# A change to a kernel

A Trainium2 kernel in Tile. Each change is traced through the code before it is run; then its result is given, and at the end why.

## The reference

~~~python
import jax, jax.numpy as jnp
from jax import lax
import numpy as np
D_MODEL = 1024
BATCH = 1
SEQ = 2048
DEPTH = 1
N_META = 16
BLOCK = 128
PAD = BLOCK - N_META
HEAD_DIM = 64
SB_HEADS = 8
SB_WIDTH = SB_HEADS * HEAD_DIM
SWA_Q_HEADS = 16
SWA_KV_HEADS = 2
SWA_GROUP = SWA_Q_HEADS // SWA_KV_HEADS
SWA_WIDTH = SWA_Q_HEADS * HEAD_DIM
SWA_KV_WIDTH = SWA_KV_HEADS * HEAD_DIM
WINDOW = 128
ROPE_THETA = 10000.0
RMS_EPS = 1e-6
SPLITS = (SB_WIDTH, SB_WIDTH, SB_WIDTH, SWA_WIDTH, SWA_KV_WIDTH, SWA_KV_WIDTH, SB_WIDTH, SWA_WIDTH, D_MODEL, D_MODEL)
IN_COLS = sum(SPLITS)
kernel_name = "hybrid_stickbreak_swa_sink_gated"
def rms_norm(x, g):
    xf = x.astype(jnp.float32)
    y = xf * lax.rsqrt(jnp.mean(xf * xf, axis=-1, keepdims=True) + RMS_EPS)
    return (y * g.astype(jnp.float32)).astype(x.dtype)
def rope(x, pos):
    half = HEAD_DIM // 2
    inv = ROPE_THETA ** (-jnp.arange(half, dtype=jnp.float32) / half)
    ang = pos.astype(jnp.float32)[:, None] * inv[None, :]
    cos = jnp.cos(ang)[None, :, None, :]
    sin = jnp.sin(ang)[None, :, None, :]
    x1 = x[..., :half].astype(jnp.float32)
    x2 = x[..., half:].astype(jnp.float32)
    out = jnp.concatenate([x1 * cos - x2 * sin, x2 * cos + x1 * sin], axis=-1)
    return out.astype(x.dtype)
def stick_breaking_attention(q, k, v, valid):
    B, L, H, d = q.shape
    scale = d ** -0.5
    outs = []
    for blk in range(L // BLOCK):
        q0 = blk * BLOCK
        end = q0 + BLOCK
        z = jnp.einsum('bqhd,bkhd->bhqk', q[:, q0:end], k[:, :end],
                       preferred_element_type=jnp.float32) * scale
        t = q0 + jnp.arange(BLOCK)
        s = jnp.arange(end)
        mask = (s[None, :] < t[:, None]) & valid[None, :end]
        log_beta = jax.nn.log_sigmoid(z)
        log_1m = jnp.where(mask, log_beta - z, 0.0)
        rev = lax.cumsum(log_1m, axis=3, reverse=True)
        suffix = jnp.concatenate([rev[..., 1:], jnp.zeros_like(rev[..., :1])], axis=-1)
        w = jnp.where(mask, jnp.exp(log_beta + suffix), 0.0)
        outs.append(jnp.einsum('bhqk,bkhd->bqhd', w.astype(v.dtype), v[:, :end]))
    return jnp.concatenate(outs, axis=1)
def sliding_window_sink_attention(q, k, v, sinks, valid):
    B, L, Hq, d = q.shape
    nb = L // BLOCK
    scale = d ** -0.5
    qb = q.reshape(B, nb, BLOCK, SWA_KV_HEADS, SWA_GROUP, d)
    def band(t):
        tb = t.reshape(B, nb, BLOCK, SWA_KV_HEADS, d)
        prev = jnp.pad(tb[:, :-1], ((0, 0), (1, 0), (0, 0), (0, 0), (0, 0)))
        return jnp.concatenate([prev, tb], axis=2)
    kb, vb = band(k), band(v)
    vblk = valid.reshape(nb, BLOCK)
    kvalid = jnp.concatenate([jnp.pad(vblk[:-1], ((1, 0), (0, 0)), constant_values=False), vblk], axis=1)
    scores = jnp.einsum('bnqhgd,bnkhd->bnhgqk', qb, kb,
                        preferred_element_type=jnp.float32) * scale
    diff = (BLOCK + jnp.arange(BLOCK))[:, None] - jnp.arange(2 * BLOCK)[None, :]
    mask = ((diff >= 0) & (diff < WINDOW))[None] & kvalid[:, None, :]
    scores = jnp.where(mask[None, :, None, None], scores, -jnp.inf)
    sink = sinks.astype(jnp.float32).reshape(SWA_KV_HEADS, SWA_GROUP)[None, None, :, :, None, None]
    sink = jnp.broadcast_to(sink, scores.shape[:-1] + (1,))
    probs = jax.nn.softmax(jnp.concatenate([scores, sink], axis=-1), axis=-1)[..., :-1]
    o = jnp.einsum('bnhgqk,bnkhd->bnqhgd', probs.astype(v.dtype), vb)
    return o.reshape(B, L, Hq * d)
def setup_inputs(seed: int = 0) -> dict:
    key = jax.random.key(seed)
    ks = jax.random.split(key, 10)
    f32 = jnp.float32
    x = jax.random.normal(ks[0], (BATCH, SEQ, D_MODEL), f32)
    meta_tokens = jax.random.normal(ks[1], (N_META, D_MODEL), f32)
    norm_gain = 1.0 + 0.02 * jax.random.normal(ks[2], (DEPTH, D_MODEL), f32)
    w_in = jax.random.normal(ks[3], (DEPTH, D_MODEL, IN_COLS), f32) * D_MODEL ** -0.5
    w_branch_sb = jax.random.normal(ks[4], (DEPTH, SB_WIDTH, D_MODEL), f32) * SB_WIDTH ** -0.5
    w_branch_swa = jax.random.normal(ks[5], (DEPTH, SWA_WIDTH, D_MODEL), f32) * SWA_WIDTH ** -0.5
    w_out = jax.random.normal(ks[6], (DEPTH, D_MODEL, D_MODEL), f32) * D_MODEL ** -0.5
    attn_sinks = jax.random.normal(ks[7], (DEPTH, SWA_Q_HEADS), f32)
    final_norm_gain = 1.0 + 0.02 * jax.random.normal(ks[8], (D_MODEL,), f32)
    return {"x": x, "meta_tokens": meta_tokens, "norm_gain": norm_gain, "w_in": w_in,
            "w_branch_sb": w_branch_sb, "w_branch_swa": w_branch_swa, "w_out": w_out,
            "attn_sinks": attn_sinks, "final_norm_gain": final_norm_gain}
def reference(x, meta_tokens, norm_gain, w_in, w_branch_sb, w_branch_swa, w_out, attn_sinks, final_norm_gain):
    B = x.shape[0]
    meta = jnp.broadcast_to(meta_tokens[None].astype(x.dtype), (B, N_META, D_MODEL))
    pad = jnp.zeros((B, PAD, D_MODEL), x.dtype)
    h = jnp.concatenate([pad, meta, x], axis=1)
    L = h.shape[1]
    idx = jnp.arange(L)
    valid = idx >= PAD
    pos = idx - PAD
    offsets = [int(o) for o in np.cumsum(SPLITS)[:-1]]
    for l in range(DEPTH):
        xn = rms_norm(h, norm_gain[l])
        proj = xn @ w_in[l]
        sb_q, sb_k, sb_v, sw_q, sw_k, sw_v, sb_z, sw_z, g_sb, g_sw = jnp.split(proj, offsets, axis=-1)
        o_sb = stick_breaking_attention(sb_q.reshape(B, L, SB_HEADS, HEAD_DIM),
                                        sb_k.reshape(B, L, SB_HEADS, HEAD_DIM),
                                        sb_v.reshape(B, L, SB_HEADS, HEAD_DIM), valid).reshape(B, L, SB_WIDTH)
        q = rope(sw_q.reshape(B, L, SWA_Q_HEADS, HEAD_DIM), pos)
        k = rope(sw_k.reshape(B, L, SWA_KV_HEADS, HEAD_DIM), pos)
        o_sw = sliding_window_sink_attention(q, k, sw_v.reshape(B, L, SWA_KV_HEADS, HEAD_DIM),
                                             attn_sinks[l], valid)
        y_sb = (o_sb * jax.nn.silu(sb_z)) @ w_branch_sb[l]
        y_sw = (o_sw * jax.nn.silu(sw_z)) @ w_branch_swa[l]
        merged = jax.nn.sigmoid(g_sb) * y_sb + jax.nn.sigmoid(g_sw) * y_sw
        h = h + merged @ w_out[l]
    return rms_norm(h, final_norm_gain)[:, BLOCK:]
_drawn_inputs = setup_inputs
def setup_inputs(seed=0):
    import zlib
    import numpy as np
    out = dict(_drawn_inputs(seed))
    spreads = {}
    factors = {'meta_tokens': 4.942, 'norm_gain': 8.0, 'attn_sinks': 8.0, 'final_norm_gain': 3.0}
    for name, (base, spread) in spreads.items():
        noise = np.random.default_rng([zlib.crc32(name.encode()), seed]).standard_normal(out[name].shape)
        drawn = base * np.exp(spread * noise) if base else spread * noise
        out[name] = __import__('jax').numpy.asarray(drawn.astype(out[name].dtype))
    for name, factor in factors.items():
        out[name] = (out[name] * factor).astype(out[name].dtype)
    return out
~~~

## The kernel

This version passes the check below. Parts that the changes do not touch are left out, as marked.

~~~python
from contextlib import ExitStack
import concourse.bass as bass
import concourse.tile as tile
from concourse import mybir
from concourse._compat import with_exitstack
F32 = mybir.dt.float32
F32R = mybir.dt.float32r
I32 = mybir.dt.int32
AF = mybir.ActivationFunctionType
ALU = mybir.AluOpType
AX = mybir.AxisListType
PSUM = bass.MemoryType.PSUM
DRAM = bass.MemoryType.DRAM
P = 128
D = 1024
KT = D // P
SEQ = 2048
NM = 16
GT = 512
RW = GT + NM
NB = SEQ // P
EPS = 1e-6
LT = (6, 5)
XS = 4
QB = 4
MID = 3
XP = (3, 7)
HS = True
SR = (1.05, 1.05)
ULAG = 3
AB = 6
QW = 6.0
SB = 4
FAST = 16
IDLE = 13
PLAIN = 2
C_SBQ, C_SBK, C_SBV, C_SWQ, C_SWK, C_SWV, C_SBZ, C_SWZ, C_GSB, C_GSW = (
    0, 512, 1024, 1536, 2560, 2688, 2816, 3328, 4352, 5376)
def f32(ap):
    return ap.bitcast(F32)
@with_exitstack
def tile_kernel(ctx, tc, x, xt, meta, metat, gain, w_in, w_sb, w_sw, w_out, sinks, fgain,
                cost, sint, ident_c, sel_c, out):
    nc = tc.nc
    V, A, G, T = nc.vector, nc.scalar, nc.gpsimd, nc.tensor
    def DMA(dst, src):
        return nc.sync.dma_start(*(t.bitcast(F32) if t.dtype == F32R else t for t in (dst, src)))
    ctx.enter_context(tc.manual_schedule(engines={mybir.EngineType.PE}))
    cp = ctx.enter_context(tc.tile_pool(name="const", bufs=1, side="left"))
    dp = ctx.enter_context(tc.tile_pool(name="dram", bufs=1, space=DRAM))
    pp = ctx.enter_context(tc.tile_pool(name="ps", bufs=1, space=PSUM))
    def ps(tag):
        return pp.tile([P, 512], F32, tag=tag, name="ps_" + tag, bufs={"g": 2, "z": 2, "t": 2, "o": 2}[tag])
    gn = cp.tile([P, KT], F32, name="gn")
    A.dma_start(gn, gain)
    A.preload_act_table_set("natural_log_exp_and_others")
    skb = cp.tile([P, 16], F32, name="skb")
    vn = cp.tile([P, 4], F32, name="vn")
    vf = cp.tile([P, 4, 8], F32, name="vf")
    vfirst = [cp.tile([P, 4, 8], F32, name=f"vf{a}") for a in range(2)]
    cp.tile([P, 88], F32, name="pad")
    ident = cp.tile([P, P], F32, name="ident")
    def late_consts(sel):
        for i in range(2):
            DMA(sel[:, i, :], sel_c)
        DMA(skb, sinks.to_broadcast([P, 16]))
    vm = cp.tile([P, 4, 2, P], F32R, name="vm")
    wm = [cp.tile([P, GT], F32R, name=f"wm{i}") for i in range(2)]
    mx = cp.tile([P, KT, 48], F32R, name="mx")
    G.memset(f32(mx), 0.0)
    idle = ps("o")
    for i in range(IDLE):
        T.matmul(idle[:, :8 * 48], lhsT=mx.rearrange("p k t -> p (k t)")[:, :P], rhs=mx.rearrange("p k t -> p (k t)"), start=True, stop=True)
    for t in (*(f32(w) for w in wm), *vfirst):
        G.memset(t, 0.0)
    def dram(name, shape, dt=F32):
        return dp.tile(shape, dt, tag=name, name=name)
    qd = [[dram(f"qd{p}_{g}", [2, P, GT], F32R) for g in range(4)] for p in range(4)]
    kd = [[dram(f"kd{p}_{g}", [2, P, GT + (NM if g == 3 else 0)], F32R) for g in range(4)] for p in range(4)]
    vd = [[dram(f"vd{p}_{g}", [2, P, 4, P], F32R) for g in range(4)] for p in range(4)]
    zs = [[dram(f"zs{p}_{g}", [P, GT]) for g in range(4)] for p in range(4)]
    zw = [[dram(f"zw{p}_{g}", [P, GT]) for g in range(4)] for p in range(8)]
    gs = [[dram(f"gs{p}_{g}", [P, GT]) for g in range(4)] for p in range(8)]
    gw = [[dram(f"gw{p}_{g}", [P, GT]) for g in range(4)] for p in range(8)]
    od = [[dram(f"od{p}_{g}", [2, P, GT]) for g in range(4)] for p in range(4)]
    ow = [[dram(f"ow{p}_{g}", [P, GT]) for g in range(4)] for p in range(8)]
    ksv = dram("ksv", [P, 4, P], F32R)
    msd = [dram(f"msd{p}", [NM, P]) for p in range(2)]
    vsv = dram("vsv", [P, 2 * P], F32R)
    vsplit, hsplit = [False], [True]
    def split(h, l, src):
        if hsplit[0]:
            A.copy(h, src)
        else:
            G.tensor_scalar(h, src, 1.0, 1.0, op0=ALU.mult, op1=ALU.mult)
        if vsplit[0]:
            V.tensor_tensor(l, src, f32(h), op=ALU.subtract)
            return
        for k in range(0, l.shape[1], 2):
            c = slice(k, k + 2)
            G.tensor_tensor(l[:, c], src[:, c], f32(h[:, c]), op=ALU.subtract)
    def evac_split(h, l, acc, scale=1.0):
        A.activation(h, acc, AF.Copy, scale=scale)
        V.scalar_tensor_tensor(l, acc, scale, f32(h), op0=ALU.mult, op1=ALU.subtract)
    def rsqrt(r, ssq, pool, mid=lambda: None, t=None):
        V.tensor_scalar(ssq, ssq, 1.0 / D, EPS, op0=ALU.mult, op1=ALU.add)
        A.activation(r, ssq, AF.Ln)
        A.activation(r, r, AF.Exp, scale=-0.5)
        mid()
        if t is None:
            t = pool.tile([P, 4], F32, tag="nwt", name="nwt", bufs=2)[:r.shape[0], :r.shape[1]]
        V.tensor_tensor(t, r, r, op=ALU.mult)
        V.tensor_tensor(t, t, ssq, op=ALU.mult)
        V.tensor_scalar(t, t, -0.5, 1.5, op0=ALU.mult, op1=ALU.add)
        V.tensor_tensor(r, r, t, op=ALU.mult)
    clock = [0.0]
    def weave(main, side, ratio, credit=0.0):
# ... lines 118 to 267 left out
    def branch_by_pairs(groups, blk, ahead, part, bank, new, gate_of, before, during, early):
# ... lines 269 to 295 left out
        rest = lambda: None
        for c in (0, 4):
# ... lines 298 to 302 left out
            rest()
# ... lines 304 to 354 left out
            rest = lambda d=b + 1, z=zb, w=w[1]: close(d, z, w)
        return rest
    def finish(ringl, blk, away, blocks, ahead):
# ... lines 358 to 508 left out
        for half, groups in enumerate(halves):
            part, merged, wo = {}, {}, {}
            def out_weights(k, ch, later=None):
                raw = small("a", AB)
                loaded[0] = DMA(raw, w_out[0, k * P:(k + 1) * P, ch * GT:(ch + 1) * GT]).ins
                ring = ringl if k < ((0, 2), (1, 3))[half][ch] else ringr
# ... lines 515 to 537 left out
            def fetch_away(keys, ring):
                with tc.issue_after(loaded[0]) if half else ExitStack():
# ... lines 540 to 558 left out
            def before(n):
# ... lines 560 to 562 left out
                if n == 0:
                    more_gates(2)
                    if half == 0:
                        fetch_away(sorted(away)[:1], ringr)
                    got["low2"] = load_low(3)
                    if half == 0:
# ... lines 569 to 605 left out
            def during(n):
                if half and n == 0:
                    late_splits(("b22", 2), ("b22", 3))
                if half and n == 4:
                    outputs_left.pop()()
                if n in (1, 2, 3):
                    keys = sorted(away)
                    if half:
                        keys = [(t, k) for t in ("t3", "t4") for k in range(HK)]
                    a, b = ((0, 3, 5, 7), (0, 2, 4, 8))[half][n - 1:n + 1]
                    late_splits(*keys[a:b])
                elif n in (4, 5, 6, 7 + half):
                    other_branch((4, 5, 6, 7 + half).index(n), groups[0], ringr)
                elif n in (9, 11, 12, 13):
                    other_branch((9, 11, 12, 13).index(n), groups[1], ringl)
            in_r = {(d, ga) for d in ((0, 2, 3, 4, 6), (0, 2, 3))[half]} | {(2, gb)}
            new = lambda d, g: (ringr if (d, g) in in_r else ringl)(F32)
            if half == 0:
                hand.enter_context(tc.manual_schedule(engines={mybir.EngineType.Activation, mybir.EngineType.DVE}))
            rest = [branch_by_pairs(groups, blk, ahead, part, bank, new, gate_of, before, during, half == 1)]
            before(14)
            if half == 0:
# ... lines 628 to 631 left out
            for d, g in [(d, g) for ds in ([0, 1], *([d] for d in range(2, 8))) for g in groups for d in ds]:
# ... lines 633 to 636 left out
                for f in rest:
                    f()
                rest = []
# ... lines 640 to 654 left out
            side = next_half(*halves[1]) if half == 0 else iter(())
            for g in groups:
                for t0 in range(0, 4, 2):
# ... lines 658 to 671 left out
                    end = (half, g, t0) == (1, groups[1], 2)
                    final = (half, g, t0) == (0, groups[1], 2)
# ... lines 674 to 718 left out
                    if half and (g, t0) == (groups[0], 0):
# ... lines 720 to 959 left out
    def window(half, groups, sp):
# ... lines 961 to 970 left out
        if half == 0:
# ... lines 972 to 1013 left out
        def sw_v():
            def use(g, acc, ms):
                n = g - groups[0]
                rows = to_rows(acc, vv[:, 4 * n:4 * n + 4, :, 0:64], vv[:, 4 * n:4 * n + 4, :, 64:128])
                def later():
# ... lines 1019 to 1021 left out
                    if half == 0 and n == 0:
# ... lines 1023 to 1042 left out
        def scores(s, g, i, st):
# ... lines 1044 to 1046 left out
            edge = half == 0 and blk == 7
# ... lines 1048 to 1299 left out
    def combined(ga, gb, pool, short, firsts, thirds):
# ... lines 1301 to 1303 left out
        def steps():
            rest = lambda: None
            for k, s in enumerate(firsts):
# ... lines 1307 to 1309 left out
                rest()
# ... lines 1311 to 1316 left out
                def rest(k=k, w=w):
                    V.tensor_tensor(t4[1][:, k, :], w, f32(t4[0][:, k, :]), op=ALU.subtract)
                yield
            rest()
# ... lines 1321 to 1344 left out
            V.tensor_tensor(s2[1], r2, f32(s2[0]), op=ALU.subtract)
        V.tensor_tensor(r4, a12, r2, op=ALU.subtract)
        if begin:
            A.copy(s4[0], r4)
        for (h, l), r in ((s2, r2), (s1, r1), (s3, r3), (s4, r4)):
            if not begin:
                A.copy(h, r)
            if r is not r2 or not begin:
                V.tensor_tensor(l, r, f32(h), op=ALU.subtract)
        (h1, l1), (h2, l2) = whole
        out.extend([(h1[:, :HK, :], l1[:, :HK, :]), (h1[:, HK:, :], l1[:, HK:, :]), (h2[:, HK:, :], l2[:, HK:, :]),
                    s1, s2, s3, s4])
    def sums_ahead(gs_, rs, short):
        ssqs = [sums() for _ in gs_]
        todo = [(g, ssq, i, f) for g, ssq in zip(gs_, ssqs) for i in range(4) for f in range(2)]
        while todo:
            for g, ssq, i, f in todo[:4]:
                t = ring_x()
                DMA(t, x[g * GT + i * P:g * GT + (i + 1) * P, f * GT:(f + 1) * GT])
                A.activation(t, t, AF.Square, accum_out=ssq[:, f, i:i + 1])
            del todo[:4]
            yield
        t, u = (short()[:, :8] for _ in range(2))
        for n, ssq in enumerate(ssqs):
            V.tensor_tensor(t[:, 4 * n:4 * n + 4], ssq[:, 0], ssq[:, 1], op=ALU.add)
        rsqrt(rs, t, tp, t=u)
    def gate_pairs(ga, gb, pairs, pool, sums_x, nxt, ordered, along, between):
        t1, t2, t3, t4 = sums_x[:4]
        b11, b21 = ((xh[ga][:, j:j + HK, :], xl[ga][:, j:j + HK, :]) for j in (0, HK))
        b22 = xh[gb][:, HK:, :], xl[gb][:, HK:, :]
        banks = iter(range(1 << 30))
        def product(a, b):
            acc = ps("gzt"[next(banks) % 3])
            (wh, wl), (h, l) = a, b
            for k in range(HK):
                T.matmul(acc, lhsT=wh[:, k, :], rhs=h[:, k, :], start=k == 0, stop=False)
                T.matmul(acc, lhsT=wh[:, k, :], rhs=l[:, k, :], start=False, stop=False)
                T.matmul(acc, lhsT=wl[:, k, :], rhs=h[:, k, :], start=False, stop=k == HK - 1)
            return acc
        def add(t, acc, u):
            V.tensor_tensor(t, acc, u, op=ALU.add)
        def gate_out(dst, t, silu):
            if silu:
                e = tmp()
                A.activation(e, t, AF.Sigmoid)
                V.tensor_tensor(t, t, e, op=ALU.mult)
            else:
                A.activation(t, t, AF.Sigmoid)
            DMA(dst, t)
        for n, ((_, cdst, csilu), (_, ddst, dsilu)) in enumerate(pairs):
            a11, a12, a22, s1, s2, s3, s4 = nxt
            end = n + 1 == len(pairs)
            if n and not end:
                nxt = []
                drain(pair_weights(pairs[n + 1][0][0], pairs[n + 1][1][0], pool, nxt))
            p, u, v, w = (tmp() for _ in range(4))
            A.copy(p, product(a11, b11))
            more = product(a12, b21)
            add(u, product(s2, t2), p)
            add(p, more, p)
            if not n:
                nxt = []
                ordered()
                drain(pair_weights(pairs[1][0][0], pairs[1][1][0], pool, nxt))
            gate_out(cdst[ga], p, csilu)
            next(along, None)
            if end:
                between()
            p3 = product(s4, b22)
            p4 = product(a22, t4)
            p5 = product(s1, t1)
            add(v, p5, u)
            add(v, p3, v)
            gate_out(cdst[gb], v, csilu)
            add(u, product(s3, t3), u)
            add(w, p5, u)
            gate_out(ddst[gb], w, dsilu)
            add(u, p4, u)
            gate_out(ddst[ga], u, dsilu)
    sbt = [lambda p=p, f=f: f(p) for f, p in ((sb_k, 0), (sb_k, 1), (sb_q, 0), (sb_v, 0), (sb_v, 1), (sb_q, 1),
                                              (sb_k, 2), (sb_v, 2), (sb_q, 2), (sb_k, 3), (sb_v, 3), (sb_q, 3))]
    sbz, swz, gsb, gsw = ([(c + p * P, dst[p], dst in (zs, zw)) for p in range(len(dst))]
                          for c, dst in ((C_SBZ, zs), (C_SWZ, zw), (C_GSB, gs), (C_GSW, gw)))
    specs = (gsb + gsw[:6] + swz + sbz + gsw[6:], gsb[:4] + swz + gsb[4:] + gsw + sbz)
    halves = ([2, 3], [0, 1])
    g0, g1 = halves[0]
    hand = ExitStack()
    hand.enter_context(tc.manual_schedule(engines={mybir.EngineType.DVE}))
    queue = ExitStack()
    queue.enter_context(tc.manual_schedule(engines={mybir.EngineType.SP}))
    with (tc.tile_pool(name="start", bufs=1, side="left") as bp,
          tc.manual_schedule(engines={mybir.EngineType.Activation})):
        hsplit[0] = vsplit[0] = True
        raws, accs, ms = [], {}, [None] * 3
        def unscaled(g, k, t, fetch=True):
            if fetch:
                DMA(t, xt[g, k])
            uh, ul = xh["u", g][:, k, :], xl["u", g][:, k, :]
            A.activation(uh, t, AF.Copy, scale=gn[:, k:k + 1])
            V.scalar_tensor_tensor(ul, t, gn[:, k:k + 1], f32(uh), op0=ALU.mult, op1=ALU.subtract)
        def wide(g, i):
            t = bp.tile([P, D], F32, tag="row0", name="row0", bufs=3)
            DMA(t, x[g * GT + i * P:g * GT + (i + 1) * P, :])
            return t
        def square(t, ssq, i, f=0):
            A.activation(t, t, AF.Square, accum_out=ssq[:, f, i:i + 1])
        def products(g, n, tag):
            accs[g, n] = ps(tag)
            drain(gemm(accs[g, n], ts[n][0], ("u", g), low_last=(g, n) == (g0, 0)))
        def meta_product(n):
            pm = ps("o")
            gemm_meta(pm, ts[n][0])
            ms[n] = meta_sum(pm)
        def scaled(g, n, rb):
            t = tmp()
            V.tensor_tensor(t, accs[g, n], rb, op=ALU.mult)
            return t
        def in_turns(*gens):
            live = list(gens)
            while live:
                live = [i for i in live if next(i, i) is not i]
        ssq0, ssq1 = sums(), sums()
        for t in (ssq0, ssq1):
            V.memset(t, 0.0)
        second = []
        def by_halves(wh, wl, raw):
            a, b = slice(0, KT // 2), slice(KT // 2, KT)
            A.copy(wh[:, a], raw[:, a])
            V.tensor_tensor(wl[:, a], raw[:, a], f32(wh[:, a]), op=ALU.subtract)
            def rest():
                A.copy(wh[:, b], raw[:, b])
                G.tensor_tensor(wl[:, b], raw[:, b], f32(wh[:, b]), op=ALU.subtract)
            second.append(rest)
        def in_parts(wh, wl, raw):
            for c in (slice(0, KT // 2), slice(KT // 2, KT)):
                A.copy(wh[:, c], raw[:, c])
                V.tensor_tensor(wl[:, c], raw[:, c], f32(wh[:, c]), op=ALU.subtract)
        raw = wp.tile([P, KT, P], F32, tag="raw", name="raw", bufs=2)
        raws.extend(bp.tile([P, GT], F32, tag="raw0", name="raw0", bufs=KT) for k in range(KT))
        DMA(raw[:, :KT // 2], w_in[C_SBK // P][:, :KT // 2])
        DMA(raws[0], xt[g0, 0])
        DMA(raw[:, KT // 2:], w_in[C_SBK // P][:, KT // 2:])
        ready[C_SBK] = weights(C_SBK, raw=raw, split=by_halves)
        ts = [sbt[0]()]
        x_tiles(("u", g0), 1)
        for k in range(KT):
            unscaled(g0, k, raws[k], k > 0)
            if k == 1:
                second[0]()
        ready[C_SBQ] = weights(C_SBQ, split=in_parts)
        ts.append(sbt[2]())
        DMA(ident, ident_c)
        ssm = squares(meta, NM, 1)
        ts.append(sbt[1]())
        products(g0, 0, "g")
        products(g0, 1, "g")
        metas = prep_meta(scales(ssm, NM, 1))
        next(metas)
        def blocks(g):
            r = slice(g * GT + 3 * P, (g + 1) * GT)
            ts = [(wide(g, i), i, 0) for i in range(3)] + [(ring_x(), 3, f) for f in range(2)]
            for t, i, f in ts[3:]:
                DMA(t, x[r, f * GT:(f + 1) * GT])
            return ts
        for t, i, f in blocks(g0):
            square(t, ssq0, i, f)
        drain(metas)
# ... lines 1512 to 1561 left out
        for n in range(3):
            ts[n][1](g0, outs[g0, n], ms[n])
        for n in range(3):
            outs[g1, n] = scaled(g1, n, rb1)
        for n in range(3):
            ts[n][1](g1, outs[g1, n], None)
        spare[0] = False
        for k in range(0, KT, 2):
            in_turns(*(normal(g1, j, new[j], rb1) for j in (k, k + 1)))
            if k == 0:
                for j in (6, 7):
                    new.append(ring_x())
                    DMA(new[j], xt[g1, j])
                for n in (0, 2):
                    DMA(msd[n // 2], ms[n])
    held = pending[:]
    del pending[:]
    for half, groups in enumerate(halves):
        gts = [lambda spec=spec: gate(*spec) for spec in specs[half]]
        with tc.tile_pool(name=f"swa{half}", bufs=1, side="left") as sp:
            m = half == 0
            begun = []
            few = 2 if m else 3
            vsplit[0] = True
            if not m:
                ts = [mk() for mk in sbt[:3]]
                rs = rs1
            if not m:
                prep(groups[1], rs)
                drain(by_group(ts, groups[:1]), by_group(ts, groups[1:]))
            sw_k, sw_v, sw_q, attend, ending, sel = window(half, groups, sp)
            if m:
                late_consts(sel)
                for j, t in put_off:
                    DMA(j, t)
                put_off = None
                queue.close()
            q = [[lambda p=p: sw_q(p) for p in (2 * s, 2 * s + 1)] for s in range(4)]
            steps = [(s, g) for s in range(4) for g in groups]
            if m:
                (wk, use_k, _), (wv, use_v, _), (wq, use_q, _) = sw_k(), sw_v(), sw_q(0)
                hold[0] = True
                drain(col_tile(wk, g0, use_k), col_tile(wv, g0, use_v), col_tile(wq, g0, use_q, bank="z"))
                flush(waiting)
                drain(lagged(col_tile(wk, g1, use_k, True, "o", "t")))
                hold[0] = False
                meta_k = pending[:]
                del pending[:]
                drain(col_tile(wv, g1, use_v, True, "z", "t"))
                pending.append(lambda: flush(waiting))
                back = tp.tile([P, GT], F32, tag="rb", name="back", bufs=1)
                for i in range(2):
                    sums_back.append(back[:NM, i * P:(i + 1) * P])
                    DMA(sums_back[i], msd[i])
                hand.close()
                vsplit[0] = False
                drain(tiles_by_tile(q[0][1:], groups[:1]))
                vsplit[0] = True
                late.extend(meta_k)
                pending.append(lambda: pending.extend(held))
            else:
                for mk, gs_ in ((sw_k, groups), (sw_v, groups), *((f, groups[:1]) for f in q[0])):
                    w, use, _ = mk()
                    for g in gs_:
                        drain(lagged(col_tile(w, g, use, bank=("g", "z")[len(begun) % 2])))
                        begun.append(g)
            drain(tiles_by_tile(sbt[3:4], groups, m))
            main = chain(*[chain(tiles_by_tile(q[s], [g]), tiles_by_tile(sbt[3 + j:4 + j], groups, m))
                           for j, (s, g) in enumerate(steps) if j], tiles_by_tile([sbt[11], *gts[:few]], groups, m))
            side = attend()
            weave(main, side, 4 * 2.15 / 20.8 * SR[half])
            ending.append(1)
            drain(side)
            flush_all()
        mid = ExitStack()
        if half == 0:
            tt = mid.enter_context(tc.tile_pool(name="mid", bufs=1, side="left"))
            short = lambda: tt.tile([P, GT], F32, tag="tt", name="tt", bufs=3)
            early = first_sums(*groups, short)
        with tc.tile_pool(name=f"sb{half}", bufs=1, side="left") as bp:
            hsplit[0] = vsplit[0] = False
            side = stick(groups, bp)
            drain(tiles_by_tile(gts[few:few + 1], groups))
            rest = 28 - FAST - PLAIN if half == 0 else 23
            cost_sb = 8 * sum(4 * (4 - g) for g in groups) * 1.31 + 16 * 0.33 + LT[half] * 0.86
            ratio = cost_sb / ((rest - few - 1) * 10.4)
            weave(tiles_by_tile(gts[few + 1:rest], groups), side, ratio)
            if half == 0:
                hsplit[0] = vsplit[0] = True
                plain = [mk() for mk in gts[rest:rest + 2]]
            drain(side)
        if half == 0:
            with tc.tile_pool(name="fast", bufs=1, side="left") as bp:
                pairs = list(zip(specs[0][-FAST::2], specs[0][-FAST + 1::2]))
                sums_x = combined(*groups, bp, short, *early)
                byhand = ExitStack()
                byhand.enter_context(tc.manual_schedule(engines={mybir.EngineType.DVE}))
                with tc.manual_schedule(engines={mybir.EngineType.Activation}):
                    for n in range(PLAIN):
                        w, use, _ = plain[n]
                        for g in groups:
                            next(sums_x[4])
                            if n + 1 == PLAIN and g == groups[1]:
                                drain(first_pair)
                            drain(lagged(col_tile(w, g, use)))
                        if n + 2 < PLAIN:
                            plain.append(gts[rest + n + 2]())
                        elif n + 2 == PLAIN:
                            nxt = []
                            first_pair = pair_weights(pairs[0][0][0], pairs[0][1][0], bp, nxt, True)
                            next(first_pair)
                    drain(sums_x[4])
                    sums_x[5]()
                rs = tp.tile([P, 8], F32, tag="rs8", name="rs", bufs=1)
                rs0, rs1 = rs[:, :4], rs[:, 4:]
                gate_pairs(*groups, pairs, bp, sums_x, nxt, byhand.close, sums_ahead(halves[1], rs, short),
                           lambda: prep(halves[1][0], rs0))
                hsplit[0] = False
            mid.close()
        else:
            ringl = rings()
            blk, away = {}, {}
            def pieces():
                made = [ringl(F32) for _ in range(43)]
                ring = slots([*(t.bitcast(F32R) for t in made[4:]), wm[0], wm[1], columns(vm[:, 0:2])])
                four = slots([squarish(t) for t in made[:4]])
                low = four(), four()
                its = [outputs_blocks(blk, away, k, *halves[0], ring, ring_x, tmp) for k in range(HK)]
                next(its[0])
                yield
                for k in range(HK):
                    if k + 1 < HK:
                        next(its[k + 1])
                    next(its[k])
                    if k == 2:
                        for i, t in enumerate(low):
                            DMA(t, w_sw[1][:, i * HK:(i + 1) * HK])
                    if k == 3:
                        raws = [quarters(load(d * P, w_sw)) for d in (0, 2)]
                        blocks.append(weight_blocks(raws, low, four))
                    yield
                    next(its[k], None)
                    yield
                ahead.append(next(blocks[0]))
                yield
                ahead.append(next(blocks[0]))
                next(blocks[0])
                yield
            blocks, ahead = [], []
            side = pieces()
            byhand = ExitStack()
            byhand.enter_context(tc.manual_schedule(engines={mybir.EngineType.Activation, mybir.EngineType.DVE}))
            next(side)
            made_w = [gts[rest]()]
            for mk in (*gts[rest + 1:], None):
                if mk:
                    made_w.append(mk())
                w, use, _ = made_w.pop(0)
                for g in groups:
                    drain(lagged(col_tile(w, g, use)))
                    next(side)
            A.preload_act_table_set("natural_log_exp_and_others")
            byhand.close()
    fst.close()
    finish(ringl, blk, away, blocks[0], ahead)
    cst.close()
_OUT = (2048, 1024)
def kernel(**inputs):
# ... lines 1730 to 1733 left out
    half = 32
    inv = np.power(10000.0, (-np.arange(half, dtype=np.float32) / np.float32(half)).astype(np.float64)).astype(np.float32)
# ... lines 1736 to 1767 left out
~~~

## The check

Each version is built for the chip and then run in the instruction-level simulator with its race detector on. The run must end, and the outputs must be finite and agree with the reference within bounds. A version can fail by a data race, a semaphore race, a deadlock, NaN or inf, wrong values, a read of memory that it has not written, or a refusal by the build. The simulator fills memory that was never written with NaN and refuses most reads of bytes that still belong to an earlier tile. Tile gives a tile its slot at its first write; tiles of one tag take their slots in the order in which the code first writes them, while other ready work may be reordered; a deadlock over slots is found when the kernel is built. The race detector takes semaphore waits and drains, with what follows from them, as order. Queue order serves between TensorE's matmuls and transposes, except in the row-tile case below; on another engine it does not order a compute instruction's write after an earlier compute instruction's read, whatever the distance. It also counts as data races, when nothing orders them, two engines on one PSUM bank and 32-partition quadrant, reads included; two matmuls from different row tiles of one tiling mode into one bank and quadrant; and two Pool instructions in which different Q7 cores both read or both write the same 16 partitions, the cores being counted from each operand's start partition. A wait on an engine's compute instruction covers its earlier compute instructions. Most reads of SBUF or PSUM bytes last written under another tensor's name are refused, padding included.

## Change 1, to the kernel above

~~~diff
--- before.py
+++ after.py
@@ -1425,7 +1425,7 @@
                                               (sb_k, 2), (sb_v, 2), (sb_q, 2), (sb_k, 3), (sb_v, 3), (sb_q, 3))]
     sbz, swz, gsb, gsw = ([(c + p * P, dst[p], dst in (zs, zw)) for p in range(len(dst))]
                           for c, dst in ((C_SBZ, zs), (C_SWZ, zw), (C_GSB, gs), (C_GSW, gw)))
-    specs = (gsb + gsw[:6] + swz + sbz + gsw[6:], gsb[:4] + swz + gsb[4:] + gsw + sbz)
+    specs = (gsb + gsw[:6] + swz + sbz + gsw[6:], gsb[:4] + swz + gsw + sbz)
     halves = ([2, 3], [0, 1])
     g0, g1 = halves[0]
     hand = ExitStack()
@@ -1642,7 +1642,7 @@
             hsplit[0] = vsplit[0] = False
             side = stick(groups, bp)
             drain(tiles_by_tile(gts[few:few + 1], groups))
-            rest = 28 - FAST - PLAIN if half == 0 else 23
+            rest = 28 - FAST - PLAIN if half == 0 else 19
             cost_sb = 8 * sum(4 * (4 - g) for g in groups) * 1.31 + 16 * 0.33 + LT[half] * 0.86
             ratio = cost_sb / ((rest - few - 1) * 10.4)
             weave(tiles_by_tile(gts[few + 1:rest], groups), side, ratio)
~~~

### Trace

1. The diff, hunk by hunk.
   - Hunk 1: `specs[1]` loses the term `gsb[4:]`. This touches column tiles `C_GSB + 4*P` to `C_GSB + 7*P` and the DRAM tiles `gs4_*` to `gs7_*`, for half 1's groups only. `specs[0]` is unchanged.
   - Hunk 2: for half 1 `rest` becomes 19 instead of 23. This moves the slices `gts[few + 1:rest]`, `gts[rest]`, `gts[rest + 1:]` and the value `ratio`. No tag, bank, semaphore or shape is named.

2. Counts. `gsb` and `gsw` have `len(gs) = len(gw) = 8` entries, `swz` has 8 and `sbz` has 4. The old `specs[1]` is 4 + 8 + 4 + 8 + 4 = 28 entries; the new one is 4 + 8 + 8 + 4 = 24. `specs[0]` stays 8 + 6 + 8 + 4 + 2 = 28, so half 0's `rest = 28 - 16 - 2 = 10` and its `pairs` are as before.

3. Does the tail loop of half 1 still match the generator `pieces()`? Before, `gts[23:28]` was five tiles; now `gts[19:24]` is five tiles.
   - `made_w` starts with `gts[rest]()`, and `(*gts[rest + 1:], None)` has 4 + 1 = 5 trips, each popping one tile. Two groups give 10 calls of `next(side)`, plus the one before the loop: 11.
   - `pieces()` yields once at the start, twice for each of `HK` values of k, and then twice more. With `HK` = 4, as eight k tiles in two halves imply, that is 1 + 8 + 2 = 11.
   - The counts agree, so no StopIteration arises and `ahead` receives both its entries. The last five specs are `gsw[7]` and the four of `sbz`, the same five as before. The shift of `rest` is consistent.

4. Do the earlier slices for half 1 lose or repeat a tile? `few = 3`:
   - `gts[:3]` goes into `main`;
   - `gts[3:4]` is drained before the weave;
   - `gts[4:19]` is 15 tiles in the weave, being `swz` (8) and `gsw[0:7]` (7);
   - `gts[19:24]` is the tail.

   The union is 0 to 23, each once. Before, the weave held 19 tiles, and the four missing ones are exactly `gsb[4:]`. `ratio` divides by (19 - 3 - 1) * 10.4 = 156 instead of 197.6, so it rises with the shorter main stream. It paces the interleaving of `weave`, whose body is left out; the denominator stays positive. No fault is shown here.

5. Who now writes `gs[4..7][0]` and `gs[4..7][1]`? The declaration is `gs = [[dram(f"gs{p}_{g}", [P, GT]) for g in range(4)] for p in range(8)]`, one separate tile with its own tag for each p and g.
   - The `gsb` entries carry `dst[p] = gs[p]`, and the destination is indexed by group (`cdst[ga]` in `gate_pairs`, for example).
   - Half 0 has `halves[0] = [2, 3]`, so its eight `gsb` entries write `gs[0..7][2]` and `gs[0..7][3]`. Its `gate_pairs` also runs on `*groups` = 2 and 3 and takes the last 16 of `specs[0]`, none of them in `gsb`.
   - Half 1 runs groups 0 and 1 and now has only `gsb[:4]`: p = 0 to 3. First trip: `gs0_0`, `gs0_1`. Last `gsb` trip: `gs3_0`, `gs3_1`. After that come only `zw`, `gw` and `zs`.

   In the printed code nothing writes `gs4_0`, `gs4_1`, up to `gs7_1`: eight tiles of 128 x 512.

6. Could another printed line compute those gates? The prologue builds only `sb_k`, `sb_q` and `window` tiles. The half 1 tail runs `gts[rest:]`, which step 3 lists. `C_GSB` appears in the printed part only in its constant and in `gsb`. Nothing replaces the four columns.

7. Are those tiles read? The reference forms `jax.nn.sigmoid(g_sb) * y_sb` over all 1024 columns and every row, so columns 512 to 1023 of rows 0 to 1023 need this gate. `finish` loops `for half, groups in enumerate(halves)` over both halves, passes `gate_of` to `branch_by_pairs`, calls `more_gates(2)`, and its later loop covers d in `[0, 1]` and then `range(2, 8)` for each g in `groups`. The lines that load a gate are left out, but d runs to 7 and g includes 0 and 1, with no printed guard that skips `gs` for p of 4 or more. Skipping them would leave the output without a required factor.

8. What does such a read meet? The tiles have no first write, so no earlier value under that name exists. The simulator's DRAM there is NaN-filled, and a read of it is a read of memory never written. If it were let through, the NaN would multiply `y_sb`, then spread through the `w_out` product to every column of those output rows. Stale finite values from half 0 cannot stand in, since each p and g has its own separate tile.

9. Remaining places: dropping producers removes uses of `ps` banks and weight buffers, with no new access and no manual semaphore among the printed lines. No new race or space growth is shown.

10. Weighing: the index adjustment is sound, but four gate tiles for both groups of half 1 lose their only printed producer while the merge still needs them. The unwritten read comes first, NaN second as its consequence. The forecast is a read of never-written memory; the remaining doubt is that the gate loads are unseen.

Verdict before the run: it reads memory that it has not written, or goes out of bounds (chance of passing: 4 in 100).

### Result

The version produced NaN or inf.

~~~text
NonfiniteError: gs4_0_210 has 65536 nan elements, 100%
~~~

## Why change 1 failed

Another version passed the same check. Against the failing version:

~~~diff
--- before.py
+++ after.py
@@ -31,7 +31,7 @@
 AB = 6
 QW = 6.0
 SB = 4
-FAST = 16
+FAST = 18
 IDLE = 13
 PLAIN = 2
 C_SBQ, C_SBK, C_SBV, C_SWQ, C_SWK, C_SWV, C_SBZ, C_SWZ, C_GSB, C_GSW = (
@@ -1425,7 +1425,7 @@
                                               (sb_k, 2), (sb_v, 2), (sb_q, 2), (sb_k, 3), (sb_v, 3), (sb_q, 3))]
     sbz, swz, gsb, gsw = ([(c + p * P, dst[p], dst in (zs, zw)) for p in range(len(dst))]
                           for c, dst in ((C_SBZ, zs), (C_SWZ, zw), (C_GSB, gs), (C_GSW, gw)))
-    specs = (gsb + gsw[:6] + swz + sbz + gsw[6:], gsb[:4] + swz + gsw + sbz)
+    specs = (gsb + gsw[:6] + swz + sbz + gsw[6:], gsb[:4] + swz + gsb[4:] + gsw + sbz)
     halves = ([2, 3], [0, 1])
     g0, g1 = halves[0]
     hand = ExitStack()
@@ -1642,7 +1642,7 @@
             hsplit[0] = vsplit[0] = False
             side = stick(groups, bp)
             drain(tiles_by_tile(gts[few:few + 1], groups))
-            rest = 28 - FAST - PLAIN if half == 0 else 19
+            rest = 28 - FAST - PLAIN if half == 0 else 23
             cost_sb = 8 * sum(4 * (4 - g) for g in groups) * 1.31 + 16 * 0.33 + LT[half] * 0.86
             ratio = cost_sb / ((rest - few - 1) * 10.4)
             weave(tiles_by_tile(gts[few + 1:rest], groups), side, ratio)
~~~

The new `specs[1]`, `gsb[:4] + swz + gsw + sbz`, drops `gsb[4:]`. Half 1 runs groups 0 and 1, and each `gsb` entry writes `dst[p]` for its group. So `gs[4..7][0]` and `gs[4..7][1]`, eight DRAM tiles, lose their only printed writer. Half 0 writes groups 2 and 3 only, and each p and g has its own tag in `gs{p}_{g}`.

The simulator fills unwritten memory with NaN. The message names `gs4_0_210`, with 65536 NaN elements, 100%: 128 * 512 = 65536, one whole [P, GT] tile that nothing stored into. The loading line in `finish` is left out, so which instruction met it is likely a gate load. The rule comes from the check's statement on NaN fill and from the code's missing producer.

The passing version restores `gsb[4:]` and with it `rest = 23`, so the last five tiles stay `gsw[7]` and `sbz`. It also sets `FAST = 18`, which in the printed code only moves half 0's slices, on groups 2 and 3, and so writes none of the eight tiles. Restoring the term is the cure: the four gates are computed again for both groups. In the original kernel the same term protected these tiles.

A chip would be harmed too (not run): the reference needs `sigmoid(g_sb)` over all 1024 columns, and those bytes would be whatever the DRAM held before.

The trace in hindsight. The cause was right, the kind ranked first was not. Steps 5 and 6 decided it: no printed producer for `gs4_0` to `gs7_1`.

Step 10 is false in "The unwritten read comes first, NaN second as its consequence": the run reported NaN in `gs4_0_210`, and no refusal of an unwritten read came before it. Step 8 had both branches and left open which applied; the NaN fill was the one that showed.

The recounts hold: 28 against 24 entries, 15 tiles in the weave, 11 calls against 11 yields, 156 against 197.6. The message names the tile but no reader, so the doubt of step 10 over the unseen gate loads is only partly settled. The value `HK` = 4 in step 3 rested on a left-out definition.

To carry over. When a work list loses an entry and its slice bounds are shifted to match, check, beyond the counts, which DRAM tile each removed entry wrote and whether a later phase still needs it. In a simulator that fills unwritten memory with NaN, such a tile can surface as NaN over its full size.
